# A change to a kernel

A Trainium2 kernel in raw Bass. Each change is traced through the code before it is run; then its result is given, and at the end why.

## The inputs

From the reference program:

~~~python
D_MODEL = 1024
BATCH = 1
SEQ = 512
DEPTH = 2
CHUNK = 64
N_EVEN = (DEPTH + 1) // 2
N_ODD = DEPTH // 2
LRU_WIDTH = 512
LRU_BLOCKS = 8
LRU_BLOCK = LRU_WIDTH // LRU_BLOCKS
LRU_CONV = 4
LRU_C = 8.0
SB_HEADS = 8
SB_HEAD_DIM = 64
SB_WIDTH = SB_HEADS * SB_HEAD_DIM
SB_QBLOCK = 128
EVEN_IN = 2 * LRU_WIDTH + 3 * SB_WIDTH
EVEN_MIX = LRU_WIDTH + SB_WIDTH
SW_HEADS = 16
SW_KV_HEADS = 4
SW_GROUPS = SW_HEADS // SW_KV_HEADS
SW_HEAD_DIM = 64
SW_WINDOW = 128
SW_WINDOW_CHUNKS = SW_WINDOW // CHUNK
ODD_IN = (SW_HEADS + 2 * SW_KV_HEADS) * SW_HEAD_DIM
ROPE_THETA = 10000.0
D_FF = 2816
FFN_CONV = 3
RMS_EPS = 1e-6
kernel_name = "hybrid_rglru_stickbreak_swa_convffn"
~~~

The reference program's inputs, by name, type and shape:

~~~text
x: float32 [1, 512, 1024]
positions: int32 [1, 512]
even_w_in: float32 [1, 1024, 2560]
even_conv_w: float32 [1, 4, 512]
even_conv_b: float32 [1, 512]
lru_w_a: float32 [1, 8, 64, 64]
lru_b_a: float32 [1, 8, 64]
lru_w_x: float32 [1, 8, 64, 64]
lru_b_x: float32 [1, 8, 64]
lru_lambda: float32 [1, 512]
even_w_out: float32 [1, 1024, 1024]
odd_w_qkv: float32 [1, 1024, 1536]
odd_sinks: float32 [1, 16]
odd_w_o: float32 [1, 1024, 1024]
ffn_w_up: float32 [2, 1024, 5632]
ffn_conv_w: float32 [2, 3, 5632]
ffn_conv_b: float32 [2, 5632]
ffn_w_down: float32 [2, 2816, 1024]
norm_mix_pre: float32 [2, 1024]
norm_mix_post: float32 [2, 1024]
norm_ffn_pre: float32 [2, 1024]
norm_ffn_post: float32 [2, 1024]
~~~

## The kernel

This version passes the check below. Parts that the changes do not touch are left out, as marked.

~~~python
from contextlib import ExitStack
import numpy as np
import concourse.bass as bass
from concourse import mybir
F32 = mybir.dt.float32
F32R = mybir.dt.float32r
BF16 = mybir.dt.bfloat16
I32 = mybir.dt.int32
ALU = mybir.AluOpType
ACT = mybir.ActivationFunctionType
AX = mybir.AxisListType
P = 128
T = 512
D = 1024
DT = D // P
TT = T // P
# ... lines 17 to 27 left out
SCALE = HD ** -0.5
RING = 3
UK = 8
# ... lines 31 to 44 left out
HALF = T // 2
N_BOUNDARY = 3
V_CONV = 64
V_CONVB, V_BA, V_BX, V_LAM = V_CONV + 16, V_CONV + 20, V_CONV + 24, V_CONV + 28
# ... lines 49 to 52 left out
    for layer in range(2):
# ... lines 54 to 74 left out
def last_square(bi, h):
    return 6 + h if bi == 1 else 4 + 3 * h
# ... lines 77 to 94 left out
def build(nc, io, out):
    es = ExitStack()
    def sem(name):
        return es.enter_context(nc.semaphore(name))
    base = (nc.sbuf_base + 31) // 32 * 32
    where = [base]
    def at(name, shape, dt, offset):
        return nc.alloc_sbuf_tensor_at(name, shape, dt, offset=offset)
# ... lines 103 to 126 left out
    ident, ones = (const[:, P * i:P * i + P] for i in range(2))
# ... lines 128 to 133 left out
    std = place("std", [P, TT], F32)
    rcol = place("rcol", [P, TT], F32)
# ... lines 136 to 138 left out
    rbc = place("rbc", [P, T], F32)
# ... lines 140 to 143 left out
    sumsq = place("sumsq", [P, T], F32)
    tmp0 = where[0]
# ... lines 146 to 152 left out
    g_hi = place("g_hi", [P, FT, T], F32R)
    g_lo = place("g_lo", [P, FT, T], F32R)
# ... lines 155 to 161 stand in the diff
        t = at(name, shape, dt, big.at_)
        big.at_ += size(shape, dt)
        assert big.at_ <= where[0], name
        return t
    SPAN = sum(T - P * j for j in range(TT))
    ROWS_AT = {3: 0, 2: T, 0: 2 * T - P, 1: 2 * T}
    KEYS_AT = {j: ROWS_AT[TT - 1 - j] for j in range(TT)}
    yb_hi = inbig("yb_hi", [P, LT, T], F32R)
    yb_lo = inbig("yb_lo", [P, LT, T], F32R)
    v0 = inbig("v0", [P, TT, LRU], F32)
    q_at = big.at_
    qT = inbig("qT", [P, LT, T], F32)
    K_AT = [big.at_, sumsq_at, tmp0 + 2 * T * 4, tmp0 + 3 * T * 4]
    kT = [inbig("kT0", [P, T], F32), sumsq] + [at(f"kT{2 + i}", [P, T], F32, tmp0 + (2 + i) * T * 4) for i in range(2)]
# ... lines 176 to 193 left out
    for layer in range(2):
# ... lines 195 to 233 left out
    ps = es.enter_context(nc.psum_tensor("ps", [P, 8 * T], F32))
    def bank(b, n=1):
        return ps[:, T * b:T * (b + n)]
# ... lines 237 to 246 left out
    def tokens_of(h):
        return slice(HALF * h, HALF * h + HALF)
# ... lines 249 to 262 left out
    def out_half_bank(u, h):
        return bank((6, 3)[h] if u == U_LAST_OUT else group_banks(group_of(u)) + h)
# ... lines 265 to 270 stand in the diff
    def sb_set(h):
        return 3 * (h % 2)
    warm_ready = sem("warm_ready")
    const_in, nearest_in, vec_in, pos_in, gates_in, sink_in = (sem(n) for n in (
        "const_in", "nearest_in", "vec_in", "pos_in", "gates_in", "sink_in"))
    x_loaded = [sem(f"x_loaded{i}") for i in range(DT)]
    first_in = [sem(f"first_in{n}") for n in range(10)]
    first_hi, first_lo, pregain_in = sem("first_hi"), sem("first_lo"), sem("pregain_in")
    w_loaded = [sem(f"w_loaded{s}") for s in range(RING + len(OWN_SLOT))]
    up_first = sem("up_first")
    w_hi_done, w_lo_done, unit_done, group_evac = (sem(n) for n in (
        "w_hi_done", "w_lo_done", "unit_done", "group_evac"))
# ... lines 283 to 292 stand in the diff
    xc_swapped = sem("xc_swapped")
    xc_center, xc_tap, gate_mm, gate_act, lru_act, lru_dve = (sem(n) for n in (
        "xc_center", "xc_tap", "gate_mm", "gate_act", "lru_act", "lru_dve"))
    y_hi_done, y_ready = sem("y_hi_done"), sem("y_ready")
    ya_hi_done, ya_ready, yb_hi_done, yb_ready = (sem(n) for n in ("ya_hi_done", "ya_ready", "yb_hi_done", "yb_ready"))
    z_mm, sig_done, left_done, w_done, w_turned, w_copied, av_mm, lru_sq = (sem(n) for n in (
        "z_mm", "sig_done", "left_done", "w_done", "w_turned", "w_copied", "av_mm", "lru_sq"))
    scaled, center, tapped, gelu_done, prod_done, g_hi_done, g_ready = (sem(n) for n in (
        "scaled", "center", "tapped", "gelu_done", "prod_done", "g_hi_done", "g_ready"))
    rope_sw = [[sem(f"rope_swapped{i}{b}") for b in range(2)] for i in range(2)]
    rope_raw, rope_tables, rope_cos, rope_mul, rope_done, v_shift, v_raw = (sem(n) for n in (
        "rope_raw", "rope_tables", "rope_cos", "rope_mul", "rope_done", "v_shift", "v_raw"))
    k_copied, sinkm_done = sem("k_copied"), sem("sinkm_done")
    s_mm, smax_done, negm_done, p_done, ex_done, sw_step, pn_done, pt_mm, pt_copied, o_mm = (sem(n) for n in (
        "s_mm", "smax_done", "negm_done", "p_done", "ex_done", "sw_step", "pn_done", "pt_mm", "pt_copied", "o_mm"))
    last_gain_in, xtok_mm, xtok_copied, mtok_mm, mtok_sq, mtok_done = (sem(n) for n in (
        "last_gain_in", "xtok_mm", "xtok_copied", "mtok_mm", "mtok_sq", "mtok_done"))
    tok_sum, tok_std, tok_rms, out_done, stored = (sem(n) for n in ("tok_sum", "tok_std", "tok_rms", "out_done", "stored"))
# ... lines 311 to 348 left out
    def _(sp_):
        def slot_free(u, i=None, per=0):
            if i is not None:
                sp_.wait_ge(unit_done, i * per + (u - RING + 1))
            elif slot_before(u) >= 0:
                sp_.wait_ge(unit_done, slot_before(u) + 1)
        def load(u, src, dst=None):
            sp_.dma_start(w_raw[buffer(u)][:] if dst is None else dst, src).then_inc(w_loaded[slot(u)], 16)
# ... lines 357 to 396 left out
        for layer in range(2):
            if layer == 1:
# ... lines 399 to 420 left out
                sp_.wait_ge(unit_done, U_QKV + N_QKV)
                load_cols(U_LAST_OUT, io["odd_w_o"], 768)
                sp_.wait_ge(rope_done, 12)
                sp_.dma_start(last_gain[:], io["norm_ffn_post"][1:2, :].broadcast_to([P, D])).then_inc(last_gain_in, 16)
            if layer == 0:
                for j in range(N_OUT):
                    if U_OUT[0] + j == U_OUT_END:
                        sp_.wait_ge(unit_done, N_IN)
# ... lines 429 to 461 left out
        for t in range(TT):
            for h in range(2):
                half = slice(h * D // 2, (h + 1) * D // 2)
                sp_.wait_ge(out_done, 2 * t + h + 1)
                sp_.dma_start(out[0, P * t:P * t + P, half], m_tok[:, t, half]).then_inc(stored, 16)
        sp_.wait_ge(stored, 16 * 2 * TT)
    @block.gpsimd
    def _(pool):
        def pre_norm(p):
            for i in range(1, DT):
                pool.wait_ge(sq_done, DT * p + i + 1)
                if i == 1:
                    pool.wait_ge(pms_mm, 2 * p)
                    ins = pool.tensor_tensor(sumsq[:], sq[0][:], sq[1][:], ALU.add)
                else:
                    pool.wait_ge(sum_done, pre_sums(p) + i - 1)
                    ins = pool.tensor_tensor(sumsq[:], sumsq[:], sq[i % 2][:], ALU.add)
                ins.then_inc(sum_done, 1)
        def whole_sums(bi, n):
# ... lines 481 to 487 stand in the diff
                    ins = pool.tensor_tensor(sumsq[:], sumsq[:], sq[i % 3][:], ALU.add)
                ins.then_inc(psum_done, 1)
        def half_sums(bi, h):
            for j in range(2):
                q = 2 + 3 * h + j
                pool.wait_ge(psq_done, post_squares(bi) + q + 1)
                for b in range(2):
                    pool.wait_ge(psum_done, post_sums(bi) + 1 + 6 * h + 2 * j + b)
                    pool.tensor_tensor(sumsq[:, tokens_of(h)], sumsq[:, tokens_of(h)], sq[q % 3][:, tokens_of(b)], ALU.add).then_inc(psum_done, 1)
        def last_sum(bi, h):
            q = last_square(bi, h)
            pool.wait_ge(psq_done, post_squares(bi) + q + 1)
            pool.wait_ge(psum_done, post_sums(bi) + (5 + 2 * h if bi == 1 else 5 + 6 * h))
            pool.tensor_tensor(sumsq[:, tokens_of(h)], sumsq[:, tokens_of(h)], sq[q % 3][:, 0:HALF], ALU.add).then_inc(psum_done, 1)
            if h == 0:
                pool.wait_ge(psq_last, 2 * bi + 1)
                pool.wait_ge(psum_done, post_sums(bi) + 6)
                pool.tensor_tensor(sumsq[:, 0:HALF], sumsq[:, 0:HALF], sq[q % 3][:, HALF:T], ALU.add).then_inc(psum_done, 1)
# ... lines 506 to 521 left out
    def _(act):
# ... lines 523 to 527 left out
        def square(p, i, src):
            if i >= 2:
                act.wait_ge(sum_done, pre_sums(p) + max(1, i - 2))
# ... lines 531 to 539 stand in the diff
            elif bi == 1:
                act.wait_ge(psum_done, post_sums(bi) + max(1, q - 3))
            elif q == 7:
                act.wait_ge(psum_done, post_sums(bi) + 7)
            else:
                act.wait_ge(psum_done, post_sums(bi) + {3: 1, 4: 1, 5: 3, 6: 5}[q])
            if q in (last_square(bi, 0), last_square(bi, 1)):
                act.activation(sq[q % 3][:, 0:HALF], src[:, 0:HALF], ACT.Square).then_inc(psq_done, 1)
# ... lines 548 to 556 stand in the diff
            act.wait_ge(first_in[n], 16)
            act.activation(w_hi[u][:, ks], w_raw[u][:, ks], ACT.Copy).then_inc(piece_signal(n, first_hi, w_hi_done), 1)
        def first_hx_hi(i):
# ... lines 560 to 566 stand in the diff
        first_split_hi(1)
        first_hx_hi(1)
        first_split_hi(2)
# ... lines 570 to 574 left out
            if i % 2 == 0:
                first_split_hi(3 + i)
            square(0, i - 2, x[:, i - 2, :])
# ... lines 578 to 584 stand in the diff
            act.wait_ge(setup_v, 3)
            act.activation(sin_t[:], ang[:], ACT.Sin).then_inc(setup_a, 1)
            act.activation(cos_t[:], angc[:], ACT.Sin).then_inc(setup_a, 1)
        def z_of(h):
            return bank(sb_set(h), 3)[:, 0:SPAN]
        def sb_sigmoids(h):
# ... lines 591 to 595 left out
            act.activation(keep[h % 2], z_of(h), ACT.Sigmoid, scale=-1.0).then_inc(sig_done, 1)
# ... lines 597 to 602 left out
        def center_tap(t):
            act.wait_ge(half_evac, 6 + t + 1)
            act.activation(xc[:, t, :], (ug, uv)[t % 2][:], ACT.Identity, scale=col(V_CONV + 12 + t),
                           bias=col(V_CONVB + t)).then_inc(xc_center, 1)
        def lru_gates():
            for t in range(LT):
                for b, (dst, bias) in enumerate(((lru_r, V_BA), (lru_i, V_BX))):
                    act.wait_ge(gate_mm, 2 * t + b + 1)
                    act.activation(dst[:, t, :], gate_bank(2 * t + b), ACT.Sigmoid, bias=col(bias + t)).then_inc(gate_act, 1)
            act.wait_ge(setup_v, 2)
            act.wait_ge(gate_act, 2 * LT)
            for t in range(LT):
                act.activation(lru_th[:, t, :], lru_r[:, t, :], ACT.Tanh, scale=plam[:, t:t + 1]).then_inc(lru_act, 1)
        def lru_decays():
            act.wait_ge(lru_act, LT)
            for t in range(LT):
                act.activation(lru_a[:, t, :], lru_r[:, t, :], ACT.Exp, scale=nlam[:, t:t + 1]).then_inc(lru_act, 1)
# ... lines 620 to 629 left out
        for p in range(PAIRS):
# ... lines 631 to 649 left out
            if p == 2:
# ... lines 651 to 656 left out
                act.activation(lru_th[:], lru_th[:], ACT.Sqrt).then_inc(lru_act, 1)
# ... lines 658 to 673 left out
        def whole_squares(bi, i, u):
            for b in range(2):
                if b == 0:
                    act.wait_ge(m_first, full_tiles(bi) + i + 1)
                else:
                    act.wait_ge(unit_done, u + 1)
                post_square(bi, 2 * i + b, bank(group_banks(group_of(u)) + b))
        def half_square(bi, h, j, u):
            if h == 0:
                act.wait_ge(ahalf_mm, a_halves(bi) + j + 1)
            else:
                act.wait_ge(unit_done, u + 1)
            post_square(bi, 6 + h if bi == 1 else 2 + 3 * h + j, out_half_bank(u, h))
        def half_out(bi, h, j, u):
            i = 3 if bi == 1 else 1 + j
            half_square(bi, h, j, u)
            act.activation(m[:, 2 * i:2 * i + 2, tokens_of(h)], halves(out_half_bank(u, h)),
                           ACT.Copy).then_inc(group_evac if h else ahalf_evac, 1)
        def raw(i):
            u = ROPE_UNITS[i]
            act.wait_ge(unit_done, u + 1)
            if i >= 2:
                act.wait_ge(rope_done, 2 * i)
            for b in range(2):
                act.activation(halves(rp[i % 2][b][:]), out_tile(u, group_banks(group_of(u)), b), ACT.Copy,
                               scale=SCALE if i else 1.0).then_inc(rope_raw, 1)
        def boundary(bi, which, layer, last, splits):
            def hi(h, i):
                act.wait_ge(x_new, 2 * DT * bi + DT * h + i + 1)
# ... lines 703 to 714 stand in the diff
                hi(0, i)
                if i == (4 if bi == 1 else 3):
                    split_hi(splits[0])
                if i == 5 and bi != 1:
# ... lines 719 to 725 stand in the diff
                if i == (3 if bi == 1 else 5):
# ... lines 727 to 736 stand in the diff
            g = group_of(u)
            act.wait_ge(scaled, f + 1)
            if i is not None or j or layer:
                act.wait_ge(prod_done, f)
            act.activation(cg[:], ug[:], ACT.Identity, scale=col(ffn_vec(layer, 2, j)), bias=col(ffn_vec(layer, 3, j))).then_inc(center, 1)
# ... lines 742 to 744 left out
            act.activation(cv[:], uv[:], ACT.Identity, scale=col(ffn_vec(layer, 2, j + FT)), bias=col(ffn_vec(layer, 3, j + FT))).then_inc(center, 1)
# ... lines 746 to 752 left out
        def token_squares(half, t):
            if half == 0 and t == TT - 1:
                act.wait_ge(unit_done, U_DOWN[1] + len(WIDE_K))
            else:
                act.wait_ge(mtok_mm, (TT - 1) * half + t + 1)
            if TT * half + t >= 2:
                act.wait_ge(mtok_sq, TT * half + t - 1)
            act.activation(sq[t % 2][:], wide_bank(half, t), ACT.Square, accum_out=narrow[:, t, half:half + 1]).then_inc(mtok_sq, 1)
        def last_down():
            n = len(WIDE_K)
            for half in range(2):
# ... lines 764 to 775 left out
                for t in range(TT):
                    token_squares(half, t)
                    if half == 1:
                        act.wait_ge(tok_sum, t + 1)
                        act.activation(std[:, t:t + 1], narrow[:, t, 4:5], ACT.Sqrt, scale=1.0 / D, bias=eps).then_inc(tok_std, 1)
# ... lines 781 to 803 left out
        boundary(1, 0, 1, [U_QKV - 1], [U_QKV + j for j in range(3)])
        raw(1)
# ... lines 806 to 815 stand in the diff
            o = 4 * (s % 2)
            act.wait_ge(negm_done, s + 1)
# ... lines 818 to 820 left out
            for e in range(8):
                kw = sw_kw(s, e % 4)
                act.activation(prob[s % 2][:, e, 0:kw], bk[:, e, 0:kw], ACT.Exp, bias=narrow[:, o, e:e + 1],
                               accum_out=narrow[:, o + 1, e:e + 1]).then_inc(p_done, 1)
            act.wait_ge(sinkm_done, s + 1)
            act.activation(narrow[:, o + 2, 0:8], narrow[:, o + 3, 0:8], ACT.Exp).then_inc(ex_done, 1)
# ... lines 827 to 855 left out
    def _(dve):
        def split_lo(u, k=UK, i=None):
            s = buffer(u)
            dve.wait_ge(w_hi_done, u + 1 if i is None else i * RING + (u + 1))
            dve.tensor_tensor(w_lo[s][:, 0:k], w_raw[s][:, 0:k], w_hi[s][:, 0:k], ALU.subtract).then_inc(w_lo_done, 1)
        def split_lo_part(u, k0, k1):
            s = buffer(u)
            dve.wait_ge(w_hi_done, u + 1)
            ins = dve.tensor_tensor(w_lo[s][:, k0:k1], w_raw[s][:, k0:k1], w_hi[s][:, k0:k1], ALU.subtract)
            if k1 == UK:
                ins.then_inc(w_lo_done, 1)
        def split_columns(u):
            s = buffer(u)
# ... lines 869 to 893 stand in the diff
            u, ks = first_piece(n)
            piece_wait(dve, n, first_hi, w_hi_done)
# ... lines 896 to 900 left out
        def first_sum(i):
            dve.wait_ge(sq_done, i + 1)
            if i == 1:
                ins = dve.tensor_tensor(sumsq[:], sq[0][:], sq[1][:], ALU.add)
            else:
                dve.wait_ge(sum_done, i - 1)
                ins = dve.tensor_tensor(sumsq[:], sumsq[:], sq[i % 2][:], ALU.add)
            ins.then_inc(sum_done, 1)
# ... lines 909 to 927 left out
        dve.wait_ge(const_in, 16)
        dve.wait_ge(vec_in, 16)
# ... lines 930 to 937 stand in the diff
            made[0] += 1
            ins.then_inc(chain, 1)
            dve.wait_ge(chain, made[0])
        def rotary_angles():
# ... lines 942 to 947 left out
            step(dve.tensor_copy(ang[:], pos_i[:]))
            step(dve.tensor_scalar(ang[:], ang[:], inv_freq, None, ALU.mult))
            step(dve.tensor_scalar(turns[:], ang[:], float(1 / (2 * np.pi)), magic, ALU.mult, ALU.add))
            step(dve.tensor_scalar(turns[:], turns[:], -magic, None, ALU.add))
            for c in (c1, c2, c3):
                step(dve.scalar_tensor_tensor(out=ang[:], in0=turns[:], scalar=-c, in1=ang[:], op0=ALU.mult, op1=ALU.add))
            step(dve.tensor_scalar(turns[:], ang[:], float(np.pi / 2), -2 * float(np.pi), ALU.is_gt, ALU.mult))
# ... lines 955 to 983 left out
        def sb_weights(h):
# ... lines 985 to 987 left out
            for q in (3, 2, 0, 1):
                n, a = P * (q + 1), ROWS_AT[q]
                ins = dve.tensor_tensor_scan(out=left_of(h, q)[:, ::-1], data0=sig[h % 2][:, a + 1:a + 1 + n][:, ::-1],
                                             data1=nearest[:, T - n:T][:, ::-1], initial=0.0, op0=ALU.mult, op1=ALU.max)
            ins.then_inc(left_done, 1)
# ... lines 993 to 997 left out
        def half_done(n):
            if n % 2:
                dve.wait_ge(unit_done, n // 2 + 1)
            else:
                dve.wait_ge(half_mm, n // 2 + 1)
        def evac_q(n, t):
            half_done(n)
            dve.tensor_tensor(qT[:, t, :], bank(half_bank(n)), rbc[:], ALU.mult).then_inc(half_evac, 1)
# ... lines 1006 to 1009 left out
        def evac_v(n, c0):
            half_done(n)
            for t in (2 * (n % 2), 2 * (n % 2) + 1):
                ins = dve.tensor_scalar(v0[:, t, c0:c0 + 256], bank(half_bank(n))[:, 256 * (t % 2):256 * (t % 2) + 256], rcol[:, t:t + 1], None, ALU.mult)
            ins.then_inc(half_evac, 1)
        def evac_xr(n, t):
# ... lines 1016 to 1018 left out
            dve.tensor_tensor((ug, uv)[t % 2][:], bank(half_bank(n)), rbc[:], ALU.mult).then_inc(half_evac, 1)
# ... lines 1020 to 1026 left out
        def evac_gr(n, t):
            half_done(n)
            dve.tensor_tensor(gr[:, t, :], bank(half_bank(n)), rbc[:], ALU.mult).then_inc(half_evac, 1)
        def evac(n):
# ... lines 1031 to 1033 left out
            elif u in (1, 6):
                evac_k(n, 2 * (u == 6) + b)
            elif u in (2, 7):
                evac_v(n, 256 * (u == 7))
            elif u in (3, 4):
                evac_xr(n, 2 * (u - 3) + b)
            else:
# ... lines 1041 to 1049 stand in the diff
        for p in range(PAIRS):
            sb_weights(2 * p)
            evac(6 + 4 * p)
            sb_weights(2 * p + 1)
            evac(7 + 4 * p)
            if p == 0:
                taps(0)
                taps(1)
                split_lo(5)
                split_lo(6)
# ... lines 1060 to 1064 left out
            if p == 1:
                split_lo(7)
# ... lines 1067 to 1101 left out
        def m_copy(bi, i, u):
            for b in range(2):
                dve.wait_ge(psq_done, post_squares(bi) + 2 * i + b + 1)
                ins = dve.tensor_copy(m[:, 2 * i + b, :], bank(group_banks(group_of(u)) + b))
            ins.then_inc(group_evac, 1)
        def last_half_a_sum(bi):
            q = last_square(bi, 0)
            for b, squared in enumerate((psq_done, psq_last)):
                dve.wait_ge(squared, 2 * bi + 1 if b else post_squares(bi) + q + 1)
                dve.wait_ge(psum_done, post_sums(bi) + 5 + b)
                dve.tensor_tensor(sumsq[:, 0:HALF], sumsq[:, 0:HALF], sq[q % 3][:, tokens_of(b)], ALU.add).then_inc(psum_done, 1)
        def out_projection(layer):
# ... lines 1114 to 1117 left out
            split_lo(u + 4)
        def boundary(bi, post, pre, last, splits):
            def normed(h, i):
# ... lines 1121 to 1128 left out
                dve.scalar_tensor_tensor(out=bank(6 + h)[:, HALF:T], in0=m[:, i, tokens_of(h)], scalar=gain(*post, i),
                                         in1=bank(6 + h)[:, 0:HALF], op0=ALU.mult, op1=ALU.mult).then_inc(post_t, 1)
            def add(h, i):
                dve.wait_ge(post_t, 2 * DT * bi + DT * h + i + 1)
                dve.tensor_tensor(x[:, i, tokens_of(h)], x[:, i, tokens_of(h)], bank(6 + h)[:, HALF:T], ALU.add).then_inc(x_new, 1)
            def lo(h, i):
# ... lines 1135 to 1143 stand in the diff
                for i in range(DT):
                    lo(h, i)
                    if i == 5 and h == 0 and bi == 1:
                        split_lo(splits[0])
# ... lines 1148 to 1164 stand in the diff
            g = group_of(u)
            b0 = group_banks(g)
            dve.wait_ge(unit_done, u + 1 if i is None else i * RING + (u + 1))
            if i is not None or j or layer:
                dve.wait_ge(tapped, 4 * f)
            dve.tensor_tensor(halves(ug[:]), out_tile(u, b0, 0), halves(rbc[:]), ALU.mult).then_inc(scaled, 1)
            dve.tensor_tensor(halves(uv[:]), out_tile(u, b0, 1), halves(rbc[:]), ALU.mult).then_inc(group_evac, 1)
            for s in (1, 2):
                for b, (src, dst) in enumerate(((ug, cg), (uv, cv))):
# ... lines 1174 to 1177 left out
                    dve.scalar_tensor_tensor(out=dst[:, s:], in0=src[:, 0:T - s], scalar=col(ffn_vec(layer, 2 - s, j + FT * b)),
# ... lines 1179 to 1189 left out
        def token_gains(half, t):
            if half == t == 0:
                dve.wait_ge(last_gain_in, 16)
            dve.wait_ge(mtok_sq, TT * half + t + 1)
# ... lines 1194 to 1200 left out
            dve.reciprocal(rcol[:, t:t + 1], std[:, t:t + 1]).then_inc(tok_rms, 1)
            dve.wait_ge(tok_rms, t + 1)
            dve.wait_ge(mtok_done, TT + t + 1)
# ... lines 1204 to 1242 left out
        def rope_finish(i):
            u = ROPE_UNITS[i]
            r, sw = rp[i % 2], rsw[i % 2]
            for b in range(2):
                src = out_tile(u, group_banks(group_of(u)), b)
                dve.wait_ge(rope_sw[i % 2][b], 64 * (i // 2 + 1))
                if i == 0:
                    ins = dve.tensor_tensor(halves(r[b][:]), src, halves(cos_t[:]), ALU.mult)
                else:
                    ins = dve.scalar_tensor_tensor(out=halves(r[b][:]), in0=src, scalar=SCALE, in1=halves(cos_t[:]),
# ... lines 1253 to 1328 left out
    def _(pe):
# ... lines 1330 to 1349 left out
        def columns(u, ks, src, b0, k_first=0, k_last=UK - 1, koff=0, signal_first=False, hooks=None):
            for b in range(2):
                for k in ks:
                    if hooks and (b, k) in hooks:
                        hooks[b, k]()
                    last = three(bank(b0 + b), *weights(u, k, b), src[0][:, k + koff, :], src[1][:, k + koff, :],
# ... lines 1356 to 1359 left out
        def tokens(u, b0, hooks):
            s = buffer(u)
            for t in range(TT):
                dst = ps[:, T * b0 + 256 * t:T * b0 + 256 * t + 256]
                tt = slice(P * t, P * t + P)
                for k in range(UK):
                    if (t, k) in hooks:
                        hooks[t, k]()
                    r = [w[s][:, k].rearrange("p b n -> p (b n)") for w in (w_hi, w_lo)]
                    last = three(dst, hx_hi[:, k, tt], hx_lo[:, k, tt], r[0], r[1], k == 0, k == UK - 1)
            return last
        hx = (hx_hi, hx_lo)
# ... lines 1372 to 1409 stand in the diff
                piece_wait(pe, u, first_hi, w_hi_done)
                for b in range(2):
# ... lines 1412 to 1418 left out
        def first_two(ready):
            first_step()
            for k in range(1, UK):
                ready(k)
                for u in range(2):
# ... lines 1424 to 1427 left out
                    if k == UK - 1:
                        last.then_inc(unit_done, 1)
        def unit(u, src, i=None, hooks=None):
            g = group_of(u)
            banks_free(g, i)
            unit_ready(u, i)
            columns(u, range(UK), src, group_banks(g), signal_first=src is y, hooks=hooks).then_inc(unit_done, 1)
        def keep_warm(n):
            for _ in range(n):
                pe.matmul(bank(4)[:, 0:HALF], warm[:, 0:P], warm[:], start=True, stop=True)
# ... lines 1438 to 1444 left out
                piece_wait(pe, n + 1, first_lo, w_lo_done)
        first_two(start_ready)
# ... lines 1447 to 1454 stand in the diff
            if u in (2, 7):
                for t in (2 * b, 2 * b + 1):
# ... lines 1457 to 1462 left out
            else:
                for k in range(UK):
                    last = three(dst, *weights(u, k, b), hx_hi[:, k, :], hx_lo[:, k, :], k == 0, k == UK - 1)
                    if k == UK - 1:
                        last.then_inc(unit_done if b else half_mm, 1)
# ... lines 1468 to 1470 left out
            last.then_inc(unit_done if b else half_mm, 1)
        def sb_z(p):
            pe.wait_ge(half_evac, (4, 4, 13, 14)[p])
            if p:
                pe.wait_ge(yb_ready, p)
            if p == 2:
                pe.wait_ge(gate_act, 2 * LT)
            for q in (3, 2, 0, 1):
                for e in range(2):
                    rows = slice(HD * e, HD * e + HD)
# ... lines 1481 to 1484 left out
        def sb_turn(h):
            pe.wait_ge(w_done, h + 1)
            c0 = T * sb_set(h)
            for j in range(TT):
                for q in range(j, TT):
                    c = c0 + KEYS_AT[j] + P * (q - j)
                    last = pe.transpose(ps[:, c:c + P], taken[h % 2][:, ROWS_AT[q] + P * j:ROWS_AT[q] + P * j + P], ident)
            last.then_inc(w_turned, 1)
        def turn_at(h, at):
            return lambda k: sb_turn(h) if k == at else None
# ... lines 1495 to 1525 left out
        def out_whole(layer, ks, first=False, end=False):
# ... lines 1527 to 1533 left out
            if end:
                last.then_inc(unit_done, 1)
        def out_half(layer, j, h, k, first, last):
            u = U_OUT[layer] + j
            hi, lo = mixer_out(layer, k)
            for b in range(2):
                dst = out_half_bank(u, h)[:, tokens_of(b)]
                ins = three(dst, *weights(u, k, b), hi[:, tokens_of(h)], lo[:, tokens_of(h)], first and b == 0, last and b == 1)
            return ins
        def down_half(u, h, k, k0):
            for b in range(2):
                dst = bank(group_banks(group_of(u)) + h)[:, tokens_of(b)]
                ins = three(dst, *weights(u, k - k0, b), g_hi[:, k, tokens_of(h)], g_lo[:, k, tokens_of(h)],
                            k == 0 and b == 0, k == FT - 1 and b == 1)
            return ins
        def first_half(u, h, k):
            for b in range(2):
                dst = bank(group_banks(group_of(u)) + h)[:, tokens_of(b)]
                ins = three(dst, *weights(u, k, b), hx_hi[:, k, tokens_of(h)], hx_lo[:, k, tokens_of(h)], k == 0 and b == 0,
                            k == UK - 1 and b == 1)
            return ins
        def first_norm(n):
# ... lines 1556 to 1563 stand in the diff
            sb_z(p)
            half(6 + 4 * p)
# ... lines 1566 to 1588 left out
        def out_halves(layer):
            bi = 2 * layer
            for h in range(2):
                step = 0
                for j in (1, 2, 3):
# ... lines 1594 to 1599 left out
                        banks_free(group_of(u))
                    for k in {(0, 1): rest, (1, 1): range(6, UK)}.get((layer, j), range(UK)):
                        if h and step == 4:
# ... lines 1603 to 1610 stand in the diff
        def down_halves():
            for h in range(2):
                for c, (k0, k1) in enumerate(DOWN_K):
# ... lines 1614 to 1616 left out
                        if c == 0:
                            banks_free(group_of(u))
# ... lines 1619 to 1626 stand in the diff
                if h == 0:
                    last.then_inc(ahalf_mm, 1)
        def first_units(bi, u):
            a_copied, evac = a_halves(bi) + (1 if bi == 1 else 3), evacuated(group_of(u) - 1)
            pe.wait_ge(ahalf_evac, a_copied)
            for j in range(2):
                unit_ready(u + j)
# ... lines 1634 to 1641 stand in the diff
            for k in range(UK):
                pe.wait_ge(hx_ready, 2 * DT + 2 * DT * bi + k + 1)
                for j in range(2):
                    last = first_half(u + j, 1, k)
                    if k == UK - 1:
                        last.then_inc(unit_done, 1)
            if bi == 1:
# ... lines 1649 to 1657 stand in the diff
            for j in range(3, 5):
                unit(u0 + j, hx)
            banks_free(group_of(u0 + 5))
            pe.wait_ge(up_first, layer + 1)
            columns(u0 + 5, range(UK), hx, group_banks(group_of(u0 + 5)),
                    hooks={(1, 0): lambda: unit_ready(u0 + 5)}).then_inc(unit_done, 1)
            for j in range(6, 8):
                unit(u0 + j, hx)
            with pe.Fori(2, 6) as i:
                for j in range(RING):
                    unit(u0 + 2 + j, hx, i=i)
            for j in range(20, FT):
                unit(u0 + j, hx)
# ... lines 1671 to 1673 left out
            for mp in range(3):
                b0 = group_banks(g_up + mp)
                banks_free(g_up + mp)
                for c, (k0, k1) in enumerate(DOWN_K):
# ... lines 1678 to 1680 left out
                    columns(u, range(k1 - k0), gg, b0, k_last=FT - 1, koff=k0, signal_first=c == 2).then_inc(unit_done, 1)
# ... lines 1682 to 1696 left out
        def last_down():
# ... lines 1698 to 1700 left out
            for c in range(n):
# ... lines 1702 to 1707 left out
                last.then_inc(unit_done, 1)
# ... lines 1709 to 1714 left out
            for c in range(WIDE_TAIL):
# ... lines 1716 to 1718 left out
                last.then_inc(unit_done, 1)
# ... lines 1720 to 1848 left out
    for layer in range(2):
# ... lines 1850 to 1884 left out
~~~

## The check

Each version is built for the chip and then run in the instruction-level simulator with its race detector on. The run must end, and the outputs must be finite and agree with the reference within bounds. A version can fail by a data race, a semaphore race, a deadlock, NaN or inf, wrong values, a read of memory that it has not written, or a refusal by the build. The simulator fills memory that was never written with NaN and refuses most reads of bytes that still belong to an earlier tile. The race detector takes semaphore waits and drains, with what follows from them, as order. Queue order serves between TensorE's matmuls and transposes, except in the row-tile case below; on another engine it does not order a compute instruction's write after an earlier compute instruction's read, whatever the distance. It also counts as data races, when nothing orders them, two engines on one PSUM bank and 32-partition quadrant, reads included; two matmuls from different row tiles of one tiling mode into one bank and quadrant; and two Pool instructions in which different Q7 cores both read or both write the same 16 partitions, the cores being counted from each operand's start partition. A wait on an engine's compute instruction covers its earlier compute instructions. Most reads of SBUF or PSUM bytes last written under another tensor's name are refused, padding included.

## Change 1, to the kernel above

~~~diff
--- before.py
+++ after.py
@@ -155,7 +155,6 @@
     where[0] += big0 - g0
     assert where[0] <= nc.sbuf_usable_end, (where[0], nc.sbuf_usable_end)
     sq = [at(f"sq{b}", [P, T], F32, tmp0 + (0, 2, 3)[b] * T * 4) for b in range(3)]
-    diag = at("diag", [P, TT, P], F32, tmp0 + T * 4)
     class big:
         at_ = big0
     def inbig(name, shape, dt):
@@ -265,6 +264,10 @@
     S_BANKS, T_BANK, O_BANK = 4, 6, 7
     def half_bank(n):
         return n if n < 4 else 6 + n % 2
+    def norm_bank(p):
+        return bank(6 if p else 4)
+    def norm_columns(p):
+        return bank(7 if p else 5)[:, 0:TT]
     def gate_bank(g):
         return bank(g % 3)
     SB_OUT = 3
@@ -283,10 +286,10 @@
     half_mm, half_evac = sem("half_mm"), sem("half_evac")
     hx_hi_done, hx_ready, post_t, x_new, m_first = (sem(n) for n in (
         "hx_hi_done", "hx_ready", "post_t", "x_new", "m_first"))
-    sq_done, sum_done, ms_mm, std_done, rcol_done, diag_done, bc_mm, rbc_done = (sem(n) for n in (
-        "sq_done", "sum_done", "ms_mm", "std_done", "rcol_done", "diag_done", "bc_mm", "rbc_done"))
-    psq_done, psum_done, pms_mm, pstd_done, prcol_done, pdiag_done, pbc_mm = (sem(n) for n in (
-        "psq_done", "psum_done", "pms_mm", "pstd_done", "prcol_done", "pdiag_done", "pbc_mm"))
+    sq_done, sum_done, ms_mm, col_mm, log_done, rbc_done, col_log, rcol_done = (sem(n) for n in (
+        "sq_done", "sum_done", "ms_mm", "col_mm", "log_done", "rbc_done", "col_log", "rcol_done"))
+    psq_done, psum_done, pms_mm, plog_done, prms_done = (sem(n) for n in (
+        "psq_done", "psum_done", "pms_mm", "plog_done", "prms_done"))
     ahalf_mm, ahalf_evac = sem("ahalf_mm"), sem("ahalf_evac")
     psq_last = sem("psq_last")
     setup_v, setup_a = sem("setup_v"), sem("setup_a")
@@ -481,7 +484,10 @@
             for i in range(1, n):
                 pool.wait_ge(psq_done, post_squares(bi) + i + 1)
                 if i == 1:
-                    pool.wait_ge(ms_mm, bi + 1)
+                    if bi == 1:
+                        pool.wait_ge(ms_mm, bi + 1)
+                    else:
+                        pool.wait_ge(col_mm, bi // 2 + 1)
                     ins = pool.tensor_tensor(sumsq[:], sq[0][:], sq[1][:], ALU.add)
                 else:
                     pool.wait_ge(psum_done, post_sums(bi) + i - 1)
@@ -531,9 +537,16 @@
             elif p:
                 act.wait_ge(pms_mm, 2 * p)
             act.activation(sq[i % 2][:], src, ACT.Square).then_inc(sq_done, 1)
-        def root(p):
+        def inverse_rms(p):
             act.wait_ge(ms_mm, p + 1)
-            act.activation(std[:], bank(7)[:, 0:TT], ACT.Sqrt, scale=1.0 / D, bias=eps).then_inc(std_done, 1)
+            act.activation(rbc[:], norm_bank(p), ACT.Ln, scale=1.0 / D, bias=eps).then_inc(log_done, 1)
+            act.wait_ge(log_done, p + 1)
+            act.activation(rbc[:], rbc[:], ACT.Exp, scale=-0.5).then_inc(rbc_done, 1)
+        def inverse_rms_columns(p):
+            act.wait_ge(col_mm, p // 2 + 1)
+            act.activation(std[:], norm_columns(p), ACT.Ln, scale=1.0 / D, bias=eps).then_inc(col_log, 1)
+            act.wait_ge(col_log, p // 2 + 1)
+            act.activation(rcol[:], std[:], ACT.Exp, scale=-0.5).then_inc(rcol_done, 1)
         def post_square(bi, q, src):
             if q < 3:
                 act.wait_ge(ms_mm, bi + 1)
@@ -548,9 +561,12 @@
                 act.activation(sq[q % 3][:, HALF:T], src[:, HALF:T], ACT.Square).then_inc(psq_last, 1)
                 return
             act.activation(sq[q % 3][:], src, ACT.Square).then_inc(psq_done, 1)
-        def post_root(bi, h):
+        def post_inverse(bi, h):
+            r = bank(6 + h)[:, 0:HALF]
             act.wait_ge(pms_mm, 2 * bi + h + 1)
-            act.activation(std[:, 2 * h:2 * h + 2], bank(7)[:, 2 * h:2 * h + 2], ACT.Sqrt, scale=1.0 / D, bias=eps).then_inc(pstd_done, 1)
+            act.activation(r, r, ACT.Ln, scale=1.0 / D, bias=eps).then_inc(plog_done, 1)
+            act.wait_ge(plog_done, 2 * bi + h + 1)
+            act.activation(r, r, ACT.Exp, scale=-0.5).then_inc(prms_done, 1)
         eps = narrow[:, 9, 0:1]
         def first_split_hi(n):
             u, ks = first_piece(n)
@@ -560,7 +576,7 @@
             act.wait_ge(x_loaded[i], 16)
             act.activation(hx_hi[:, i, :], x[:, i, :], ACT.Identity, scale=gain(0, 0, i)).then_inc(hx_hi_done, 1)
         act.dma_start(vec[:, 0:16], io["vectors"][:, 0:16]).then_inc(pregain_in, 16)
-        act.preload_act_table_set("sqrt_and_others")
+        act.preload_act_table_set("natural_log_exp_and_others")
         act.wait_ge(pregain_in, 16)
         first_hx_hi(0)
         act.wait_ge(first_hi, 1)
@@ -578,7 +594,8 @@
         for i in (DT - 2, DT - 1):
             square(0, i, x[:, i, :])
         split_hi(2)
-        root(0)
+        inverse_rms(0)
+        inverse_rms_columns(0)
         act.wait_ge(setup_v, 1)
         act.activation(narrow[:, 1, 0:LT], narrow[:, 0, 0:LT], ACT.Exp, scale=-1.0).then_inc(setup_a, 1)
         def sines():
@@ -703,12 +720,12 @@
                 act.activation(hx_hi[:, i, tokens_of(h)], x[:, i, tokens_of(h)], ACT.Identity,
                                scale=gain(which, layer, i)).then_inc(hx_hi_done, 1)
             if bi == 1:
-                act.preload_act_table_set("sqrt_and_others")
+                act.preload_act_table_set("natural_log_exp_and_others")
             for j, v in enumerate(last):
                 half_out(bi, 0, j, v)
                 if bi != 1 and j == 1:
                     split_hi(last[-1] + 1)
-            post_root(bi, 0)
+            post_inverse(bi, 0)
             if bi != 1:
                 half_out(bi, 1, 0, last[0])
             for i in range(DT):
@@ -719,7 +736,7 @@
                     half_out(bi, 1, 1, last[1])
             half_out(bi, 1, len(last) - 1, last[-1])
             split_hi(splits[1])
-            post_root(bi, 1)
+            post_inverse(bi, 1)
             for i in range(DT):
                 hi(1, i)
                 square(bi + 1, i, x[:, i, :])
@@ -727,10 +744,13 @@
                     split_hi(splits[2])
             if bi == 1:
                 raw(0)
-            root(bi + 1)
+            inverse_rms(bi + 1)
+            if bi == 1:
+                inverse_rms_columns(2)
         def out_projection(layer):
             u = U_OUT[layer]
-            act.preload_act_table_set("sqrt_and_others")
+            if layer == 0:
+                act.preload_act_table_set("natural_log_exp_and_others")
             whole_squares(2 * layer, 0, u)
         def ffn_up(layer, j, u, i=None):
             f = FT * layer + j
@@ -806,10 +826,10 @@
         split_hi(U_QKV + 3)
         split_hi(U_QKV + 4)
         act.wait_ge(unit_done, U_V + 1)
+        act.wait_ge(rcol_done, 2)
         for t in range(TT):
             c0 = T * group_banks(group_of(U_V)) + 256 * t
             act.activation(v1[:, t, :], ps[:, c0:c0 + 256], ACT.Identity, scale=rcol[:, t:t + 1]).then_inc(v_raw, 1)
-        act.preload_act_table_set("natural_log_exp_and_others")
         split_hi(U_QKV + 5)
         raw(2)
         def sw_exp(s):
@@ -869,25 +889,6 @@
             dve.wait_ge(w_hi_done, u + 1)
             for b, done in enumerate((up_first, w_lo_done)):
                 dve.tensor_tensor(w_lo[s][:, :, b], w_raw[s][:, :, b], w_hi[s][:, :, b], ALU.subtract).then_inc(done, 1)
-        def inverse_rms(p):
-            dve.wait_ge(std_done, p + 1)
-            if p:
-                dve.wait_ge(pdiag_done, 2 * p)
-            dve.reciprocal(rcol[:], std[:]).then_inc(rcol_done, 1)
-            dve.wait_ge(rcol_done, p + 1)
-            for t in range(TT):
-                ins = dve.tensor_scalar(diag[:, t, :], ident, rcol[:, t:t + 1], None, ALU.mult)
-            ins.then_inc(diag_done, 1)
-        def post_inverse(bi, h):
-            dve.wait_ge(pstd_done, 2 * bi + h + 1)
-            dve.reciprocal(rcol[:, 2 * h:2 * h + 2], std[:, 2 * h:2 * h + 2]).then_inc(prcol_done, 1)
-            dve.wait_ge(prcol_done, 2 * bi + h + 1)
-            for t in (2 * h, 2 * h + 1):
-                ins = dve.tensor_scalar(diag[:, t, :], ident, rcol[:, t:t + 1], None, ALU.mult)
-            ins.then_inc(pdiag_done, 1)
-        def spread(p):
-            dve.wait_ge(bc_mm, p + 1)
-            dve.tensor_copy(rbc[:], bank(6 if p else 4)).then_inc(rbc_done, 1)
         dve.memset(narrow[:, 9, 0:1], EPS)
         dve.memset(warm[:], 1.0).then_inc(warm_ready, 1)
         def first_split_lo(n):
@@ -930,8 +931,6 @@
         lam = vec[:, V_LAM:V_LAM + LT]
         dve.scalar_tensor_tensor(out=narrow[:, 0, 0:LT], in0=lam, scalar=-1.0, in1=lam, op0=ALU.mult, op1=ALU.max).then_inc(setup_v, 1)
         split_lo(2)
-        inverse_rms(0)
-        spread(0)
         chain = sem("setup_chain")
         made = [0]
         def step(ins):
@@ -1041,9 +1040,12 @@
                 evac_gr(n, 2 * (u - 8) + b)
         dve.wait_ge(rbc_done, 1)
         for n in range(4):
+            if n == 3:
+                dve.wait_ge(col_mm, 1)
             evac(n)
         softplus_lambda()
         split_lo(3)
+        dve.wait_ge(rcol_done, 1)
         evac(4)
         split_lo(4)
         evac(5)
@@ -1135,9 +1137,8 @@
                 dve.wait_ge(hx_hi_done, DT + 2 * DT * bi + DT * h + i + 1)
                 dve.scalar_tensor_tensor(out=hx_lo[:, i, tokens_of(h)], in0=x[:, i, tokens_of(h)], scalar=gain(*pre, i),
                                          in1=hx_hi[:, i, tokens_of(h)], op0=ALU.mult, op1=ALU.subtract).then_inc(hx_ready, 1)
-            post_inverse(bi, 0)
             for h in range(2):
-                dve.wait_ge(pbc_mm, 2 * bi + h + 1)
+                dve.wait_ge(prms_done, 2 * bi + h + 1)
                 for i in range(2):
                     normed(h, i)
                     add(h, i)
@@ -1148,17 +1149,11 @@
                     if i + 2 < DT:
                         normed(h, i + 2)
                         add(h, i + 2)
-                if h == 0 and bi == 1:
-                    split_lo_part(splits[1], 0, UK // 2)
-                    post_inverse(bi, 1)
-                    split_lo_part(splits[1], UK // 2, UK)
-                elif h == 0:
-                    split_lo(splits[0])
-                    post_inverse(bi, 1)
+                if h == 0:
+                    if bi != 1:
+                        split_lo(splits[0])
                     split_lo(splits[1])
             split_lo(splits[2])
-            inverse_rms(bi + 1)
-            spread(bi + 1)
             dve.wait_ge(rbc_done, bi + 2)
         def ffn_up(layer, j, u, i=None):
             f = FT * layer + j
@@ -1372,38 +1367,23 @@
         y = (y_hi, y_lo)
         gg = (g_hi, g_lo)
         def mean_square(p):
-            if p:
-                pe.wait_ge(pstd_done, 2 * p)
             pe.wait_ge(sum_done, pre_sums(p + 1))
-            for t in range(TT):
-                last = pe.matmul(bank(7)[:, t:t + 1], sumsq[:, P * t:P * t + P], ones[:, 0:1], start=t == 0, stop=t == TT - 1)
-            last.then_inc(ms_mm, 1)
+            pe.matmul(norm_bank(p), ones, sumsq[:], start=True, stop=True).then_inc(ms_mm, 1)
+            if p % 2 == 0:
+                for t in range(TT):
+                    last = pe.matmul(norm_columns(p)[:, t:t + 1], sumsq[:, P * t:P * t + P], ones[:, 0:1], start=t == 0, stop=t == TT - 1)
+                last.then_inc(col_mm, 1)
         def post_mean_square(bi, h):
-            if h:
-                pe.wait_ge(pstd_done, 2 * bi + 1)
-            else:
-                pe.wait_ge(std_done, bi + 1)
             pe.wait_ge(psum_done, post_sums(bi) + (7 + h if bi == 1 else 7 + 5 * h))
             if h:
                 pe.wait_ge(psq_last, 2 * bi + 2)
-            q = last_square(bi, h)
-            for t in (2 * h, 2 * h + 1):
-                c = P * (t - 2 * h)
-                srcs = (sumsq[:, P * t:P * t + P], sq[q % 3][:, HALF + c:HALF + c + P])[0:h + 1]
-                for i, src in enumerate(srcs):
-                    last = pe.matmul(bank(7)[:, t:t + 1], src, ones[:, 0:1], start=i == 0 and t == 2 * h, stop=i == h and t == 2 * h + 1)
-            last.then_inc(pms_mm, 1)
-        def post_spread(bi, h):
-            pe.wait_ge(pdiag_done, 2 * bi + h + 1)
-            if h:
-                pe.wait_ge(pstd_done, 2 * bi + 2)
             elif bi == 2:
                 pe.wait_ge(ahalf_evac, a_halves(2) + 3)
-            pe.matmul(bank(6 + h)[:, 0:HALF], ones, diag[:, 2 * h:2 * h + 2, :].rearrange("p t c -> p (t c)"),
-                      start=True, stop=True).then_inc(pbc_mm, 1)
-        def spread(n):
-            pe.wait_ge(diag_done, n + 1)
-            pe.matmul(bank(6 if n else 4), ones, diag[:].rearrange("p t c -> p (t c)"), start=True, stop=True).then_inc(bc_mm, 1)
+            q = last_square(bi, h)
+            srcs = (sumsq[:, tokens_of(h)], sq[q % 3][:, HALF:T])[0:h + 1]
+            for i, src in enumerate(srcs):
+                last = pe.matmul(bank(6 + h)[:, 0:HALF], ones, src, start=i == 0, stop=i == h)
+            last.then_inc(pms_mm, 1)
         def first_step():
             pe.wait_ge(hx_hi_done, 1)
             for u in range(2):
@@ -1447,8 +1427,6 @@
         def half(n, between=None):
             u, b = n // 2, n % 2
             dst = bank(half_bank(n))
-            if n == 5:
-                pe.wait_ge(std_done, 1)
             if n >= 6:
                 pe.wait_ge(half_evac, n - 1)
             unit_ready(u)
@@ -1556,8 +1534,6 @@
             if n == 3:
                 pe.wait_ge(const_in, 16)
                 mean_square(0)
-            if n == 9:
-                spread(0)
         half(4, first_norm)
         half(5)
         for p in range(PAIRS):
@@ -1603,8 +1579,6 @@
                             if layer == 0:
                                 pe.wait_ge(group_evac, 1)
                             post_mean_square(bi, 0)
-                        if h and step == 6:
-                            post_spread(bi, 0)
                         step += 1
                         last = out_half(layer, j, h, k, k == 0 and (layer, j) != (0, 1), k == UK - 1)
                     last.then_inc(unit_done if h else ahalf_mm, 1)
@@ -1619,8 +1593,6 @@
                     for k in range(k0, k1):
                         if h and k == 4:
                             post_mean_square(1, 0)
-                        if h and k == 6:
-                            post_spread(1, 0)
                         last = down_half(u, h, k, k0)
                     if h:
                         last.then_inc(unit_done, 1)
@@ -1634,8 +1606,6 @@
                 for k in range(UK):
                     if j == 0 and k == 5:
                         post_mean_square(bi, 1)
-                    if j == 0 and k == 7:
-                        post_spread(bi, 1)
                     pe.wait_ge(hx_ready, DT + 2 * DT * bi + k + 1)
                     first_half(u + j, 0, k)
             pe.wait_ge(group_evac, evac)
@@ -1649,9 +1619,9 @@
                 banks_free(group_of(u + 2))
                 unit_ready(u + 2)
                 tokens(u + 2, group_banks(group_of(u + 2)),
-                       {(0, 2): lambda: mean_square(2), (1, 4): lambda: spread(2)}).then_inc(unit_done, 1)
+                       {(0, 2): lambda: mean_square(2)}).then_inc(unit_done, 1)
             else:
-                unit(u + 2, hx, hooks={(0, 1): lambda: mean_square(bi + 1), (0, 6): lambda: spread(bi + 1)})
+                unit(u + 2, hx, hooks={(0, 1): lambda: mean_square(bi + 1)})
         def ffn(layer, bi):
             u0 = U_UP[layer]
             first_units(bi, u0)
~~~

### Trace

1. Hunks in diff order.
- `diag` goes; it lay in the tmp region beside `sq`.
- `norm_bank(p)` is bank 4 for p=0, else 6. `norm_columns(p)` is columns 0:4 of bank 5 for p=0, else 7.
- Semaphores `std_done`, `diag_done`, `bc_mm`, `pstd_done`, `prcol_done`, `pdiag_done` and `pbc_mm` go. `col_mm`, `log_done`, `col_log`, `plog_done` and `prms_done` come.
- Pool `whole_sums`: the first write of `sumsq` waits on `ms_mm` (bi 1) or `col_mm` (bi 0, 2).
- ACT: `inverse_rms` (PSUM to `rbc`, Ln then Exp), `inverse_rms_columns` (to `std`, `rcol`), `post_inverse` (in place in bank 6+h). Table preloads change.
- ACT `v1` waits `rcol_done` 2.
- DVE: its inverse, post-inverse and spread functions go. `evac(3)` waits `col_mm` 1, `evac(4)` waits `rcol_done` 1, and the boundary waits `prms_done`.
- PE: `mean_square` and `post_mean_square` use `ones` as the stationary operand. Spreads and their hooks go, as does the `std_done` wait in `half(5)`.

2. Arithmetic. `pe.matmul(norm_bank(p), ones, sumsq[:])` gives the partition sum of each token on every partition, 512 fp32 columns, one bank. Assuming `ones` is the all-ones block, Ln(sum/D + eps) then Exp(-0.5·) gives the inverse rms. The column form gives [P,4] as before: the first of four matmuls has `start`, the others hit columns with clear bits and overwrite, as the Trainium skill's PSUM page describes. Values are right; the spline errors listed for exp are of order 1e-5 relative.

3. Post norm: do `srcs` match the sums? h=0 takes `sumsq[:, 0:256]`; h=1 takes `sumsq[:, 256:512]` plus `sq[q % 3][:, HALF:T]` in one accumulation into bank 7 columns 0:256. The old code used the same two sources per 128-token slice. The wait on `psq_last` at 2·bi+2 still precedes the second. The values close.

4. Post norm banks. ACT does Ln and Exp in place on bank 6+h, then `prms_done` reaches 2·bi+h+1, on which DVE waits before `normed(h, i)` reads `bank(6 + h)[:, 0:HALF]`. While ACT works on bank 7 for h=1, DVE works on bank 6, a different bank. The second in-place op waits on `plog_done`. ACT may read and write fp32 in PSUM. This closes.

5. Later pre-norms, p=1..3. Does `mean_square` writing bank 6 (or 7 columns at p=2) meet DVE's `add(h, i)` reads? It waits `sum_done` for all eight squares. Each square follows `hi(1, i)`, which waits `x_new` for that h=1 add; the last such increment covers the earlier DVE work on banks 6 and 7. Closed.

6. `sumsq` after p=2. PE reads it for `ms_mm` and again for the columns. Pool's first post sum waits `col_mm, bi // 2 + 1`: bi=0 waits 1, bi=2 waits 2, the counts at p=0 and p=2. For bi=1, p=1 issues no columns, and `ms_mm` 2 covers it. Closed.

7. `sumsq` at p=0. `kT` is `[kT0, sumsq, ...]`, and `evac_k(3, 1)` addresses kT[1], which is `sumsq`. `rbc_done` 1 only implies `ms_mm`, before the column matmuls. The inserted `if n == 3: dve.wait_ge(col_mm, 1)` orders PE's last read before that overwrite. Closed by that line.

8. Readers of `rcol`: `evac_v(4)` is the first, and `dve.wait_ge(rcol_done, 1)` stands before `evac(4)`. ACT `v1` waits `rcol_done` 2, the p=2 count. Closed.

9. Bank 4 at p=0. ACT's Ln reads bank 4, then Exp gives `rbc_done` 1. DVE waits on it before `evac(0)`; PE's `sb_z(0)` waits `half_evac` 4. The chain reaches PE, so bank 4 can be rewritten.

10. Bank 5 at p=0: who rewrites it, and does that wait for ACT's column Ln? ACT issues `inverse_rms(0)`, then `inverse_rms_columns(0)`, whose first op reads `norm_columns(0)` = `bank(5)[:, 0:TT]` and increments `col_log`. The next writer is `sb_z(0)`: `sb_set(1)` is 3, so head 1's scores occupy `bank(3, 3)[:, 0:SPAN]`, SPAN = 512+384+256+128 = 1280. `ROWS_AT[1]` is 1024, so row q=1 lands at columns 0:256 of bank 5, over the very four columns.

11. Trace the waits before that write. PE order is `half(4, first_norm)`, `half(5)`, `sb_z(0)`. `half(5)` no longer waits on anything from the norm; its `unit_ready(2)` needs the splits of unit 2, and ACT's `split_hi(2)` precedes `inverse_rms(0)`. `sb_z(0)` waits `half_evac` 4, and both `if p` conditions are false. `evac(0..3)` each add one (the `6 + t + 1` count in `center_tap` agrees), so 4 is reached when `evac(3)` ends.

12. What does DVE know by then? `rbc_done` 1 comes from the Exp on `rbc`, issued before the column Ln; a wait on an instruction covers earlier ones, not later ones. `col_mm` 1 is PE's own increment and says nothing of ACT's read. `rcol_done` 1, which would cover the Ln, is waited on only after `evac(3)`, `softplus_lambda()` and `split_lo(3)`, so it reaches PE at `half_evac` 5 at the earliest. The `setup_a` Exp also follows the columns on ACT, and `softplus_lambda` likewise stands after `evac(3)`.

13. Could another edge help? `col_log` is waited on by ACT only. The four lines of the `sb_z` inner loop and the body of `evac_k` are left out; nothing printed in or around them shows a wait on `rcol_done` or `col_log`. Before the change bank 5 had no norm reader, so an old wait there had no need to cover this. In time the Ln probably finishes well ahead, with four DVE evacuations between, but the detector counts waits and drains, not durations.

14. So ACT's read of bank 5 columns 0:4 and PE's write of the head 1 scores to the same bytes and quadrants are unordered. The Trainium skill's PSUM page says PE writes against ACT reads on one bank and quadrant must be kept apart by semaphores.

15. Remaining places. `rbc` overwritten by ACT at p≥1: its DVE readers come earlier in DVE order than the adds whose `x_new` ACT waits on. `sb_z` also writes bank 4 for head 1, closed in step 9. Removing `std_done` before bank 7 in `half(5)` is safe, since p=0 no longer uses bank 7. Deadlock: `evac(3)` waits on matmuls issued in `first_norm`, inside `half(4)`, which waits on no evacuation; no cycle appears.

16. Weighing: arithmetic, counts and later banks close. The one fault is the missing order from ACT's column Ln on bank 5 to `sb_z(0)`. It rests on printed waits, with a small reserve for the omitted lines. Forecast: the race detector reports a data race on PSUM bank 5 early in layer 0.

Verdict before the run: it fails with a data race (chance of passing: 14 in 100).

### Result

The version failed with a data race.

~~~text
PsumBankConflict: PSUM bank conflict (core 0): PE WRITE(ps) and the earlier Activation READ(ps) both use PSUM bank 5, partitions 0-31, and nothing orders them: the earlier instruction is Activation instruction #30 and engine PE is only synchronized with Activation instructions through #29.
Prior Instruction I-673 : ACT Activation wait:S[col_mm]>=1 out=[dt.float32@std_69_set:[[4, 128], [1, 4]]] in=[dt.float32@ps_set+2560:[[4096, 128], [1, 4]], dt.float32@narrow_68_set+72:[[80, 128], [1, 1]], 0.0009765625, 0] func=ActivationFunctionType.Ln  update:S[col_log]++1
Current Instruction I-3920 :  PE Matmult out=[dt.float32@ps_set+2560:[[4096, 128], [1, 256]]] in=[dt.float32@kT0_91_set+32768:[[512, 64], [1, 256]], dt.float32@qT_90_set+131200:[[2048, 64], [1, 128]]] start_tensor_calc=True stop_tensor_calc=True tile_size=(64, 128) tile_position=(64, 0)  update:S[z_mm]++1
~~~

## Trying a fix

Steps 10 to 14 found this fault. I-673, waiting on `col_mm` and updating `col_log`, is the column Ln of `norm_columns(0)`; I-3920, updating `z_mm`, is `sb_z(0)` at byte 2560 of the row-tiled scores. Its PE write needs a `col_log` wait.

~~~diff
--- before.py
+++ after.py
@@ -1450,4 +1450,6 @@
         def sb_z(p):
             pe.wait_ge(half_evac, (4, 4, 13, 14)[p])
+            if p == 0:
+                pe.wait_ge(col_log, 1)
             if p:
                 pe.wait_ge(yb_ready, p)
~~~

`col_log` reaches 1 when ACT's column Ln ends, so every score write of `sb_z(0)` follows that read. The Ln needs only `col_mm` 1, which PE issues inside `half(4, first_norm)`, earlier in its own order, so no cycle arises. The second `col_log` increment waits for `col_mm` 2, issued after this wait. At p=2 bank 7 is next written in the attention, after ACT's later work. A fault in later, partly omitted code remains the risk. Chance of passing: 83 in 100.

The patched version passed the check.

The run confirms that `col_log` orders the pair and that no later fault trips the check; the patched version was not run on a chip. The patch cures the fault. It also holds back the scores outside bank 5. The cause's "byte 2560" is wrong: 2560 counts fp32 elements, 5·512. "Needs only `col_mm` 1" leaves out ACT's earlier queue. That bank 7 is next written in the attention was a guess at left-out lines. The write does not need a wait on `col_log` itself: a wait for `rcol_done` 1, from the ACT op after the column Ln, would order the pair too.

## Why change 1 failed

The deciding rule is the check's, and the Trainium skill's PSUM page agrees: engines on one bank and quadrant must be kept apart by semaphores. Before the change the columns lay in bank 7, read by the Sqrt, and `half(5)` waited `std_done`. On a chip an overlapping read returns wrong data with a collision error; the four evacuations before the PE write make an overlap unlikely (not run).

The trace in hindsight. The forecast was right, and steps 10 to 13 decided it; they hold. Step 1 says too much of `ones`: it is stationary in the full-width matmuls, while the column matmuls of `mean_square` keep slices of `sumsq` stationary, which changes nothing in the verdict. Steps 7 and 13 rested partly on left-out lines, the `evac_k` body and the inner loop of `sb_z`; step 11 relied on the unseen `unit_ready`. The result settles step 13's doubt: no hidden wait orders the pair. The patched version shows that the other places closed in steps 2 to 9 and 15 hold in the simulator.

To carry over. When a PSUM bank gains a reader, check that the next access by any other engine to the same bank and quadrant is ordered after that read, for example by a wait that leads back to a signal on it or on a later compute instruction of its engine. A wait on the reading engine's preceding op does not cover the read.
